# A change to a kernel

A Trainium2 kernel in Tile. Each change is traced through the code before it is run; then its result is given, and at the end why.

## The inputs

From the reference program:

~~~python
D_MODEL = 1024
BATCH = 1
SEQ = 1024
DEPTH = 2
DEC_BATCH = 8
DEC_SEQ = 4
PAST_LEN = 4096
PAGE_SIZE = 128
ATT_HEADS = 8
ATT_KV_HEADS = 2
HEAD_DIM = 64
GROUP = ATT_HEADS // ATT_KV_HEADS
ATT_WIDTH = ATT_HEADS * HEAD_DIM
KV_WIDTH = ATT_KV_HEADS * HEAD_DIM
WINDOW = 128
Q_BLOCK = 128
ROT_DIM = HEAD_DIM // 4
ROPE_THETA = 500000.0
HG_HEADS = 4
HG_DK = 128
HG_DV = 128
HG_KEY_WIDTH = HG_HEADS * HG_DK
HG_VAL_WIDTH = HG_HEADS * HG_DV
HG_CHUNK = 32
MIX_WIDTH = ATT_WIDTH + HG_VAL_WIDTH
IN_WIDTH = ATT_WIDTH + 2 * KV_WIDTH + 2 * HG_KEY_WIDTH + 2 * HG_VAL_WIDTH
D_FF = 4 * D_MODEL
EPS = 1e-6
kernel_name = 'hymba_swa_sink_hgrn2_decoder_step'
_drawn_inputs = setup_inputs
def setup_inputs(seed: int = 0) -> dict:
    key = jax.random.key(seed)
    ks = jax.random.split(key, 16)
    f32 = jnp.float32
    nrm = lambda k, shape: jax.random.normal(k, shape, dtype=f32)
    return {
        'x_prompt': nrm(ks[0], (BATCH, SEQ, D_MODEL)),
        'x_sample': nrm(ks[1], (DEC_BATCH, DEC_SEQ, D_MODEL)),
        'cache_k': nrm(ks[2], (DEPTH, DEC_BATCH, WINDOW, ATT_KV_HEADS, HEAD_DIM)),
        'cache_v': nrm(ks[3], (DEPTH, DEC_BATCH, WINDOW, ATT_KV_HEADS, HEAD_DIM)),
        'state_hgrn': 0.3 * nrm(ks[4], (DEPTH, DEC_BATCH, HG_HEADS, HG_DK, HG_DV)),
        'attn_norm': 1.0 + 0.02 * nrm(ks[5], (DEPTH, D_MODEL)),
        'w_in': nrm(ks[6], (DEPTH, D_MODEL, IN_WIDTH)) * D_MODEL ** -0.5,
        'att_sinks': 0.5 * nrm(ks[7], (DEPTH, ATT_HEADS)),
        'hgrn_lower_bounds': 0.1 * nrm(ks[8], (DEPTH, HG_KEY_WIDTH)),
        'hgrn_out_norm': 1.0 + 0.02 * nrm(ks[9], (DEPTH, HG_DV)),
        'w_o': nrm(ks[10], (DEPTH, MIX_WIDTH, D_MODEL)) * MIX_WIDTH ** -0.5,
        'mlp_norm': 1.0 + 0.02 * nrm(ks[11], (DEPTH, D_MODEL)),
        'w_up': nrm(ks[12], (DEPTH, D_MODEL, D_FF)) * D_MODEL ** -0.5,
        'w_down': nrm(ks[13], (DEPTH, D_FF, D_MODEL)) * D_FF ** -0.5,
        'final_norm': 1.0 + 0.02 * nrm(ks[14], (D_MODEL,)),
    }
def setup_inputs(seed=0):
    import zlib
    import numpy as np
    out = dict(_drawn_inputs(seed))
    spreads = {}
    factors = {'att_sinks': 148.734, 'hgrn_out_norm': 5.361, 'final_norm': 23.164, 'mlp_norm': 4.012}
    for name, (base, spread) in spreads.items():
        noise = np.random.default_rng([zlib.crc32(name.encode()), seed]).standard_normal(out[name].shape)
        drawn = base * np.exp(spread * noise) if base else spread * noise
        out[name] = __import__('jax').numpy.asarray(drawn.astype(out[name].dtype))
    for name, factor in factors.items():
        out[name] = (out[name] * factor).astype(out[name].dtype)
    return out
~~~

## The kernel

This version passes the check below. Parts that the changes do not touch are left out, as marked.

~~~python
import itertools
from contextlib import ExitStack
import concourse.bass as bass
import concourse.tile as tile
from concourse import mybir
from concourse._compat import with_exitstack
F32 = mybir.dt.float32
F32R = mybir.dt.float32r
U8 = mybir.dt.uint8
AF = mybir.ActivationFunctionType
ALU = mybir.AluOpType
AX = mybir.AxisListType
PSUM = bass.MemoryType.PSUM
P = 128
D = 1024
KD = D // P
NP = 1024
NS = 32
T = NP + NS
DEPTH = 2
NB = 8
DFF = 4096
IN_W = 2816
EPS = 1e-6
NEG = -1e30
HALF = [(0, 512), (512, 544)]
CHUNK = [[(0, 512)], [(0, 272), (272, 272)]]
LATENCY = 0.0
STEP = 0.1
SLACK = 6.0
TSW = 1.5
URGENT = 6.0
LP = 2
# ... lines 34 to 37 left out
LO = 0
PER = 1
KEY_E = 'V'
PRD_E = 'G'
QRY_E = 'V'
RAW = 3
E = mybir.EngineType
ENGINES = {E.PE, E.Activation, E.DVE, E.Pool, E.SP}
NPRE = 4
RP = 4
TAIL = [(0, (0, 512)), (1, (0, 352)), (1, (352, 192))]
# ... lines 49 to 54 stand in the diff
@with_exitstack
def tile_hybrid_step(
    ctx: ExitStack, tc: tile.TileContext,
    xt, ck, ckt, cv, st, an, mn, fn, win, wo, wu, wd, sinkb, srow, lbr, onr,
    ident_d, amask_d, smask_d, lmask_d, slmask_d, bmask_d, sel_d, cos_d, sin_d,
    yt, nkp, nvp, nsp, nks, nvs, nss,
):
    nc = tc.nc
    TE = nc.tensor
    clock, slack, port = [0.0], [0.0], [0.0]
# ... lines 65 to 73 stand in the diff
        return lo, lo + 1 + sum((c - 1) * d for d, c in rest), p, p + n
    def conflicts(x, write):
        a = state[key(x)] = [e for e in state.get(key(x), []) if e[1].end is None or e[1].end > clock[0]]
        lo, hi, p, q = extent(x)
        return [op for (l, h, r, t), op, w in a if (write or w) and l < hi and lo < h and r < q and p < t]
    def access(x, write, op):
        state.setdefault(key(x), []).append((extent(x), op, write))
    def ended(ops):
        return all(op.end is not None and op.end <= clock[0] for op in ops)
    def fresh(t, ring, bufs):
        r = rings.setdefault(ring, [])
        r.append(key(t[:, 0:1]))
        if len(r) > bufs:
            state[r[-1]] = [((0, 1 << 30, 0, P), op, False) for _, op, _ in state.get(r.pop(0), [])]
        return t
    def slot(ring, bufs, n=1):
        r = rings.get(ring, [])
        return all(ended(e[1] for e in state.get(k, [])) for k in r[:max(n - bufs + len(r), 0)])
    def there(x):
        return ended(op for _, op, w in state.get(key(x), []) if w)
    class Op:
        def __init__(self, eng, ins, outs, emit, cost, after=(), port=False):
            self.eng, self.emit, self.cost, self.end, self.port = eng, emit, cost, None, port
            self.prio, self.est, self.left, self.wake = clock[0] + slack[0], clock[0], 0, []
            self.seq = next(count)
            for op in {op for x in ins for op in conflicts(x, False)} | {
                    op for x in list(outs) + list(after) for op in conflicts(x, True)}:
                if op.end is None:
                    op.wake.append(self)
# ... lines 103 to 124 left out
    def advance(t):
        while True:
            first, eng = min(((max(e.at, min(op.est for op in e.ready)), i) for i, e in enumerate(engines) if e.ready),
# ... lines 128 to 130 left out
            eng = engines[eng]
            min((op for op in eng.ready if op.est <= first), key=lambda op: (op.prio + eng.extra(op), op.seq)).start(first)
    def drain(keys=None):
        while any(e.ready for e in engines) and (keys is None or any(
                op.end is None for k in keys for _, op, _ in state.get(k, []))):
            advance(advance(clock[0]))
    class Pool:
        def __init__(self, name, side="left"):
            self.guard = tc.tile_pool(name=name, bufs=1, reuse_waits="tile", side=side)
            self.pool, self.keys, self.used = self.guard.__enter__(), [], False
        def tile(self, *args, **kw):
            t = self.pool.tile(*args, **kw)
            self.keys.append(key(t[:, 0:1]))
            return t
# ... lines 145 to 189 left out
    V = Engine(nc.vector, lambda op, out, kw: 0.06 + cols(out if op != "tensor_reduce" else kw["in_"]) * (
        6.3e-3 if op == "reciprocal" else 0.7e-3 if op in ("tensor_scalar", "tensor_copy") else 1.05e-3), 0.13)
    S = Scalar(nc.scalar, act_cost, 0.14)
# ... lines 193 to 197 left out
    def dma(out, in_, after=()):
        own = lambda x: [x] if not x.tensor.name.startswith("o_") else []
        Op(DQ, own(in_), own(out), lambda: nc.sync.dma_start(out=out, in_=in_),
           lambda: 0.05 + cols(out) * out.shape[0] * 4 / 3.6e5, after).func = None
    const = ctx.enter_context(tc.tile_pool(name="const", bufs=1))
    wpool = ctx.enter_context(tc.tile_pool(name="wpool", bufs=2))
    act = ctx.enter_context(tc.tile_pool(name="act", bufs=16))
    psA = ctx.enter_context(tc.tile_pool(name="psA", bufs=2, space=PSUM))
    psM = ctx.enter_context(tc.tile_pool(name="psM", bufs=4, space=PSUM))
    dram = ctx.enter_context(tc.tile_pool(name="dram", bufs=1, space=bass.MemoryType.DRAM))
    ctx.enter_context(tc.manual_schedule(engines=ENGINES))
    def mx(name, own=False):
        tag, bufs = (name, 1) if own else ("mx", 4)
        return fresh(psM.tile([P, 512], F32, tag=tag, name=name, bufs=bufs), tag, bufs)
    def load_const(src, shape, name, dt=F32):
        t = const.tile(list(shape), dt, name=name)
        dma(out=t, in_=src)
        return t
    eps_t = const.tile([P, 1], F32, name="eps_t")
    V.memset(eps_t, EPS)
    qbd = const.tile([P, 2, 4, 2, 4, 4], F32, name="qbd")
    G.memset(qbd, 0.0)
    carry = const.tile([P, 4, P], F32, name="carry")
    ones_r = const.tile([P, P], F32R, name="ones_r")
    V.memset(carry[:, 0], 1.0)
    V.tensor_copy(out=ones_r, in_=carry[:, 0])
    ones = ones_r.bitcast(F32)
    rstd = [const.tile([P, n], F32, name=f"rstd{h}") for h, (_, n) in enumerate(HALF)]
    lmask = const.tile([P, 7 * 128], U8, name="lmask")
# ... lines 227 to 232 stand in the diff
    def tensor(t, out, ins, first, emit):
        wait = [op for x in ins for op in conflicts(x, False)] + (conflicts(out, True) if first else [])
        wait = [op for op in wait if not isinstance(op, Done)]
        while any(op.end is None for op in wait):
            advance(advance(clock[0]))
        clock[0] = max([op.end for op in wait] + [clock[0]]) + t
        advance(clock[0])
        emit()
        op = Done(clock[0] + 0.2 + LATENCY)
        for x in ins:
            access(x, False, op)
        access(out, True, op)
    def mm(out, lhsT, rhs, **kw):
        n, m = cols(rhs), out.shape[0]
        t = max(256, n) * 4.25e-4 + 0.0094 if rhs.dtype == F32R else max(
            0.224 * m / P, n * {64: 1.04e-3, 32: 0.58e-3}.get(m, 1.75e-3))
# ... lines 249 to 251 left out
    class Lane:
        def __init__(self, gens=(), banks=1, slack=0.0):
            self.q, self.done, self.need, self.banks, self.slack = list(gens), 0, [], banks, slack
        def add(self, gen):
            self.q.append(gen)
        def ready(self):
            return self.q and all(there(x) for x in self.need if x is not None) and slot("mx", 4, self.banks)
        def step(self):
            slack[0] = self.slack
            try:
                self.need = next(self.q[0]) or []
# ... lines 263 to 267 left out
    att, hg = Lane(banks=AB, slack=AS), Lane(banks=HB, slack=HS)
    tasks = []
    def spawn(gen):
        tasks.append(Lane([gen]))
        return tasks[-1]
    def run(dense):
        more = True
        while more or tasks or att.q or hg.q:
            t0 = clock[0]
            if more:
                try:
                    next(dense)
# ... lines 280 to 287 left out
                advance(clock[0])
    def view(t, offset, *dims):
        a = t[:, 0:1]
        return bass.AP(a.tensor, a.offset + offset, [list(a.ap[0])] + [list(d) for d in dims])
    def split(src, name, tag, pool, shape, scale=None):
        hi = fresh(pool.tile(shape, F32R, tag=tag, name=name + "h"), tag, 16)
        lo = fresh(pool.tile(shape, F32R, tag=tag, name=name + "l"), tag, 16)
        sc = 1.0 if scale is None else scale
        S.activation(out=hi, in_=src, func=AF.Identity, scale=sc)
        V.scalar_tensor_tensor(
            out=lo, in0=src, scalar=sc, in1=hi.bitcast(F32), op0=ALU.mult, op1=ALU.subtract)
# ... lines 299 to 336 stand in the diff
                    (V if o else G).tensor_tensor(out=lo, in0=raw[:, o:o + 512], in1=hi.bitcast(F32), op=ALU.subtract)
# ... lines 338 to 351 stand in the diff
    def bank(own=True):
        return fresh(psA.tile([P, 512], F32, tag="acc", name="acc"), "acc", 2) if own else mx("acc")
    def part(acc, w, x, k, o=0, n=512):
        for i, (a, b) in enumerate(((0, 0), (0, 1), (1, 0))):
            mm(acc[:, :n], w[k][a], x[k][b][:, o:o + n], start=(k == 0 and i == 0),
               stop=(k == len(w) - 1 and i == 2))
    def product(acc, w, x, o=0, n=512):
        for k in range(len(w)):
            part(acc, w, x, k, o, n)
            if k % PER == PER - 1 and k < len(w) - 1:
                yield
    def dense(w, x, chunk, evac, need=None, acc=None):
        o, n = chunk
        if acc is None:
            while not slot("acc", 2) and not (wide[0] and slot("mx", 4)):
                yield
            acc = bank(slot("acc", 2))
            yield from product(acc, w, x, o, n)
        while need is not None and not rstd_ok[need]:
            yield
        slack[0] = -URGENT
        evac(acc[:, :n], o, n)
        slack[0] = 0.0
        yield
    rstd_ok = [False, False]
    def reciprocal(x):
        n = x.shape[-1]
        for o in range(0, n, n // RP):
            V.reciprocal(out=x[:, o:o + n // RP], in_=x[:, o:o + n // RP])
    class Norm:
        def __init__(self, pool, h, chunks=None, ring=None, direct=0, share=False):
            self.h, self.chunks, self.direct, self.share = h, chunks or CHUNK[h], direct, share
            self.o, self.n = self.chunks[0][0], sum(n for _, n in self.chunks)
            self.ring = ring or (lambda name, bufs, dt=F32: fresh(
                pool.tile([P, 544], dt, tag=name, name=name, bufs=bufs), name, bufs))
            self.ss = []
            rstd_ok[h] = False
        def add(self, k, x):
            x = x[:, self.o:self.o + self.n]
            new = k < 2 or k >= KD + 1 - self.direct
            sq = (self.ring("ss", 2) if k < 2 else self.ring("tmp", 3))[:, :self.n]
            if self.share and k % 2:
                G.tensor_tensor(out=sq, in0=x, in1=x, op=ALU.mult)
            else:
                S.activation(out=sq, in_=x, func=AF.Square)
            if new:
                self.ss.append(sq)
            else:
                (V if k % 2 or self.share else G).tensor_tensor(out=self.ss[k % 2], in0=self.ss[k % 2], in1=sq, op=ALU.add)
        def finish(self):
            ss, h = self.ss, self.h
            if not self.direct:
                V.tensor_tensor(out=ss[1], in0=ss[0], in1=ss[1], op=ALU.add)
                hi, lo = (self.ring("tmp", 3, F32R)[:, :self.n] for _ in range(2))
                S.activation(out=hi, in_=ss[1], func=AF.Copy)
                V.tensor_tensor(out=lo, in0=ss[1], in1=hi.bitcast(F32), op=ALU.subtract)
                ss = [hi, lo]
            yield ss
            for o, n in self.chunks:
                ps = mx("ssp")
                for i, t in enumerate(ss):
                    mm(ps[:, :n], ones if self.direct else ones_r, t[:, o - self.o:o - self.o + n], start=(i == 0), stop=(i == len(ss) - 1))
                S.activation(out=rstd[h][:, o:o + n], in_=ps[:, :n], func=AF.Sqrt, scale=1.0 / D, bias=eps_t)
                reciprocal(rstd[h][:, o:o + n])
            rstd_ok[h] = True
    def make_xg(xt, g, h, k):
        return split(xt[k][h], f"xg{h}", f"A{h}", act, [P, HALF[h][1]], scale=g[:, k:k + 1])
    poolR = Pool("init", "right")
    W = Weights()
    for l in range(DEPTH):
        for h in range(2):
# ... lines 423 to 435 stand in the diff
    W.last = W.index[DEPTH - 1, "down", NG - 1, 0, 0]
    def x_tiles(pool):
        return [[pool.tile([P, n], F32, name=f"xT{k}_{h}", tag=f"xT{k}_{h}") for h, (_, n) in enumerate(HALF)]
                for k in range(KD)]
    poolR.used = True
    xT0 = x_tiles(poolR)
    def load_x(k, h):
        base, n = HALF[h]
        dma(out=xT0[k][h], in_=xt[k, :, base:base + n])
    an_t = load_const(an, [P, DEPTH, KD], "an_t")
    W.load(2, [lambda: load_x(0, 0)])
    load_x(1, 0)
    W.load(2, [lambda: load_x(2, 0)])
    W.reach(1, V)
    for k in range(3, KD):
        load_x(k, 0)
    W.load()
    W.reach(2)
    lb_in = load_const(lbr, [P, DEPTH, 4], "lb_in")
    ident = load_const(ident_d, [P, P], "ident")
    lm_t = poolR.tile([P, 7 * 128], F32, name="lm_t", tag="lm_t")
    dma(out=lm_t, in_=lmask_d)
    G.tensor_copy(out=lmask, in_=lm_t)
    on_t = load_const(onr, [P, DEPTH], "on_t")
    slack[0] = 10.0
    for k in range(KD):
        load_x(k, 1)
    amask = load_const(amask_d, [P, 6 * P], "amask")
    sink_t = load_const(sinkb, [P, DEPTH, 4, 2], "sink_t")
# ... lines 465 to 468 left out
    mn_t = load_const(mn, [P, DEPTH, KD], "mn_t")
    fn_t = load_const(fn, [P, KD], "fn_t")
    slm_t = poolR.tile([NS, 2, 16], F32, name="slm_t", tag="slm_t")
    dma(out=slm_t, in_=slmask_d)
    G.tensor_copy(out=slmask, in_=slm_t)
    slack[0] = 0.0
    nsink = const.tile([P, DEPTH, 4, 2], F32, name="nsink")
    V.tensor_scalar(out=nsink, in0=sink_t, scalar1=-1.0, scalar2=None, op0=ALU.mult)
    nsrow = const.tile([P, DEPTH], F32, name="nsrow")
    V.tensor_scalar(out=nsrow, in0=srow_t, scalar1=-1.0, scalar2=None, op0=ALU.mult)
# ... lines 479 to 482 left out
    V.tensor_tensor(out=pmx, in0=lb_in[:, 0, :], in1=lb_in[:, 1, :], op=ALU.max)
    for l in range(DEPTH):
        V.tensor_tensor(out=pe[:, l, :], in0=lb_in[:, l, :], in1=pmx, op=ALU.subtract)
    S.activation(out=pe, in_=pe, func=AF.Exp)
    V.tensor_tensor(out=pmx, in0=pe[:, 0, :], in1=pe[:, 1, :], op=ALU.add)
    V.reciprocal(out=pmx, in_=pmx)
    for l in range(DEPTH):
        V.tensor_tensor(out=pe[:, l, :], in0=pe[:, l, :], in1=pmx, op=ALU.mult)
    V.tensor_tensor(out=pmx, in0=pe[:, 0, :], in1=pe[:, 1, :], op=ALU.add)
    for l in range(DEPTH):
        cum = pe[:, 0, :] if l == 0 else pmx
        V.tensor_tensor(out=lb[:, l, :], in0=cum, in1=pe[:, 0, :], op=ALU.subtract)
    V.tensor_scalar(out=lb, in0=lb, scalar1=0.0, scalar2=None, op0=ALU.max)
    V.tensor_scalar(out=om, in0=lb, scalar1=-1.0, scalar2=1.0, op0=ALU.mult, op1=ALU.add)
    def start(xg, tH):
        ring = lambda name, bufs: tH({"ss": "mixH", "tmp": "gt"}[name], 2)
        pre = [bank(b < 2) for b in range(NPRE)]
        def operands(h):
            for k in range(KD):
                if h:
                    yield [xT0[k][h]]
                    slack[0] = 10.0
                xg[h].append(make_xg(xT0, an_t[:, 0], h, k))
                if h == 0:
                    if k == 0:
                        norm = Norm(None, h, ring=ring, direct=1, share=True)
                    norm.add(k, xT0[k][h])
                slack[0] = 0.0
            if h:
                while not rstd_ok[0]:
                    yield
                norm = Norm(None, h, ring=ring, direct=1, share=True)
                slack[0] = 10.0
                for k in range(KD):
                    norm.add(k, xT0[k][h])
                slack[0] = 0.0
                poolR.used = False
# ... lines 520 to 526 stand in the diff
        spawn(wait(need, first))
        spawn(second)
        for b in range(2, NPRE):
            yield from product(pre[b], W.get((0, 0, *ORDER[0][b])), xg[0])
            yield
        return pre
    def wait(need, gen):
        yield need
        yield from gen
    def mixer(l, xg, pre, before):
        poolH, poolA = Pool(f"hg{l}"), None
        att0, hg0 = att.done, hg.done
        def tile_of(pool):
            def t(tag, bufs=1, shape=None, name=None, dt=F32):
                return fresh(pool().tile(shape or [P, 544], dt, tag=tag, name=name or tag, bufs=bufs), tag, bufs)
# ... lines 542 to 544 left out
        if l == 0:
            pre = yield from start(xg, tH)
        mixhl = [[None] * KD, [None] * KD]
        spilled, free = [[], []], [False, False]
        def split_mix(k, h, t):
            n = HALF[h][1]
            mixhl[h][k] = split(t[:, :n], f"mx{h}", f"A{h}", act, [P, n])
        samples = []
        def load_mix(k, h):
            base, n = HALF[h]
            t = tH("mixH", 2, name="mixL")
            dma(out=t[:, :n], in_=mixd[l][k, :, base:base + n], after=samples if h == 1 and k < 4 else ())
            split_mix(k, h, t)
        def spill_mix(k, h, t, n):
            base = HALF[h][0]
# ... lines 560 to 575 left out
        def attention(h, m, q):
# ... lines 577 to 579 left out
            def scores(cc):
# ... lines 581 to 584 left out
                banks = [mx("sps").rearrange("p (c s) -> p c s", c=2) for _ in range(2)]
# ... lines 586 to 593 left out
                for j, sps in enumerate(banks):
                    p_ = tA("pr", 4, [P, 2, 256])
                    pr.append(p_)
                    for i, lo in enumerate(lows):
                        V.tensor_tensor_reduce(
                            out=p_[:, i, lo:], in0=sps[:, i, lo:],
                            in1=view(amask, (2 * cc + (3 - cc) * i) * P + lo, [1, 256 - lo]),
                            scale=0.125, scalar=NEG, op0=ALU.add, op1=ALU.max, accum_out=mxs[:, j, i:i + 1])
# ... lines 602 to 725 left out
        def hgrn(h, hd, s):
            base, n = HALF[h]
# ... lines 728 to 804 left out
            kt = tH("kt", 1, [P, 4, P])
# ... lines 806 to 820 left out
            ss = tH("S", 1, [P, 4, P])
# ... lines 822 to 886 left out
        for h in range(2):
            base, n = HALF[h]
# ... lines 889 to 968 left out
            for i, (kind, m) in enumerate(ORDER[h]):
# ... lines 970 to 984 left out
                def ev(ps, o, w):
                    V.tensor_tensor(out=z[:, o:o + w], in0=ps, in1=rstd[h][:, o:o + w], op=ALU.mult)
# ... lines 987 to 1027 left out
                elif kind == "h":
# ... lines 1029 to 1031 left out
                    def chain(h=h, m=m, s=s):
                        yield [s["q"], s["k"]]
                        yield from hgrn(h, m, s)
                    hg.add(chain())
                elif kind == "i":
                    zuse[-1] = spawn(hv_work(z, s))
                elif kind == "g":
                    gt = tH("gt", 2)
                    S.activation(out=gt[:, :n], in_=z[:, :n], func=AF.Sigmoid)
                    V.scalar_tensor_tensor(out=gt[:, :n], in0=z[:, :n], scalar=on_t[:, l:l + 1], in1=gt[:, :n],
                                           op0=ALU.mult, op1=ALU.mult)
                    s["gt"] = gt
            set_free(h)
        def finish_att():
            while att.done - att0 < 8:
                yield
            poolA.close()
        def finish_hg():
            while hg.done - hg0 < 8 or states[-1].q:
                yield
            poolH.close()
        def half1_done():
            while None in mixhl[0]:
                yield
        return finish_att, finish_hg, half1_done, mixhl
    def main():
        xg, pre, before = [[], []], [], poolR
        for l in range(DEPTH):
            finish_att, finish_hg, half1_done, mixhl = yield from mixer(l, xg, pre, before)
            yield from half1_done()
            pre = []
            while len(pre) < 2 and att.done < 8 * l + 8:
# ... lines 1064 to 1070 stand in the diff
            xT = x_tiles(poolX)
            ldt = lambda: fresh(poolX.tile([P, 544], F32, tag="tmp", name="xl", bufs=1), "xl", 1)
            wide[0] = False
# ... lines 1074 to 1080 stand in the diff
                    for m in range(KD):
                        while len(got) <= m:
                            yield
                        norm.add(m, got[m])
# ... lines 1085 to 1091 stand in the diff
                    def ev(ps, o, w_):
                        V.tensor_tensor(out=xT[m][h][:, o:o + w_], in0=ps, in1=xl[:, o:o + w_], op=ALU.add)
# ... lines 1094 to 1132 stand in the diff
                if last and l == DEPTH - 1:
                    order = [(0, m, hc) for hc in TAIL for m in range(KD)]
                    W.split_last()
                elif last:
                    order = [(i, m, hc) for i in range(2) for m in range(KD) for hc in cs if hc[0] == i]
                for rep, m, (h, chunk) in order:
                    base, n = HALF[h]
# ... lines 1140 to 1147 stand in the diff
            def after(h, chunk, m):
                o, n = chunk
                c = slice(o, o + n)
                if l < DEPTH - 1:
# ... lines 1152 to 1158 stand in the diff
                    base, n = HALF[h]
                    dma(out=xd[l + 1][m, :, base:base + n], in_=xT[m][h])
                    if m == KD - 1:
                        spawn(norms[h].finish())
# ... lines 1163 to 1169 stand in the diff
                    yield from norm.finish()
                    slack[0] = 4.0 if i < 2 else 0.0
                    t0, per = HALF[h][0] + o, 544 // n
                    for k0 in range(0, KD, per):
                        ks = range(k0, min(k0 + per, KD))
                        y = fresh(act.tile([P, 544], F32, tag="A1", name="y"), "A1", 16)
                        for j, k in enumerate(ks):
                            yk = y[:, j * n:(j + 1) * n]
                            if k % 3 == 1:
                                G.tensor_tensor(out=yk, in0=xT[k][h][:, c], in1=rstd[h][:, c], op=ALU.mult)
                            else:
                                V.scalar_tensor_tensor(out=yk, in0=xT[k][h][:, c], scalar=fn_t[:, k:k + 1],
                                                       in1=rstd[h][:, c], op0=ALU.mult, op1=ALU.mult)
                        dma(out=yt[k0:ks[-1] + 1, :, t0:t0 + n].rearrange("k p t -> p k t"),
                            in_=y[:, 0:len(ks) * n].rearrange("p (k t) -> p k t", t=n))
                    slack[0] = 0.0
                if m % 3 == 1:
# ... lines 1187 to 1205 stand in the diff
                yield from product(pre[0], W.get((l + 1, 0, *ORDER[0][0])), xg[0])
                yield
            while tasks or poolU.busy():
                yield
            poolU.close()
        poolX.close()
    run(main())
    drain()
def _order():
    import numpy as np
    p = np.arange(1024).reshape(2, 4, 128)
    return np.concatenate([p[:, :2], p[:, 2:, ::-1]], axis=1).reshape(-1)
def _constants():
# ... lines 1219 to 1222 left out
    own, rev = np.where(c <= r, 0.0, NEG), np.where(c >= r, 0.0, NEG)
    nr, rn = np.where(c + r >= 127, 0.0, NEG), np.where(c + r <= 127, 0.0, NEG)
    amask = np.concatenate([rn, own, nr, rev, own, rev], axis=1).astype(f)
# ... lines 1226 to 1228 left out
    for g in range(2):
        ok = (new // 4 == row_b + 4 * g) & (new % 4 <= row_t)
        sm.append(np.concatenate([np.where(c >= row_t, 0.0, NEG), np.where(ok, 0.0, NEG)], axis=1))
    smask = np.stack(sm, axis=1).astype(f)
    lm = np.zeros((128, 7, 2, 64), f)
    for i, L in enumerate(LEVELS):
# ... lines 1235 to 1254 left out
    return dict(ident=np.eye(128, dtype=f), amask=amask, smask=smask, lmask=lm.reshape(128, -1), slmask=slm, bmask=bm, sel=sel, cos=cos, sin=sin)
def kernel(**inputs):
# ... lines 1257 to 1263 left out
    for kind, m in ORDER[0]:
# ... lines 1265 to 1298 left out
    got = _run(nc, [arrays], core_ids=[0]).results[0]
# ... lines 1300 to 1308 left out
~~~

## The check

Each version is built for the chip and then run in the instruction-level simulator with its race detector on. The run must end, and the outputs must be finite and agree with the reference within bounds. A version can fail by a data race, a semaphore race, a deadlock, NaN or inf, wrong values, a read of memory that it has not written, or a refusal by the build. The simulator fills memory that was never written with NaN and refuses most reads of bytes that still belong to an earlier tile. Tile gives a tile its slot at its first write; tiles of one tag take their slots in the order in which the code first writes them, while other ready work may be reordered; a deadlock over slots is found when the kernel is built.

## Change 1, to the kernel above

~~~diff
--- before.py
+++ after.py
@@ -49,6 +49,8 @@
 LEVELS = [1, 2, 4, 8, 16, 32, 64]
 SWAP = [*range(8, 16), *range(8), *range(16, 32)]
 FG = 4
+WINO = [("A11", "B11"), ("S3", "T3"), ("S2", "T2"), ("A12", "B21"), ("S1", "T1"), ("S4", "B22"), ("A22", "T4")]
+MORD = [0, 4, 1, 5, 2, 6, 3, 7]
 NG = DFF // (P * FG)
 UNIT = KD * P
 ORDER = [[('f', 0), ('h', 0), ('i', 0), ('k', 0), ('v', 0), ('q', 0), ('f', 1), ('g', 0), ('h', 1), ('i', 1), ('q', 1), ('g', 1), ('q', 2), ('f', 2), ('h', 2), ('i', 2), ('q', 3), ('g', 2), ('f', 3), ('h', 3), ('i', 3), ('g', 3)], [('k', 0), ('v', 0), ('i', 0), ('q', 0), ('f', 0), ('h', 0), ('g', 0), ('q', 1), ('f', 1), ('h', 1), ('q', 2), ('i', 1), ('g', 1), ('f', 2), ('q', 3), ('h', 2), ('g', 2), ('i', 2), ('f', 3), ('h', 3), ('g', 3), ('i', 3)]]
@@ -65,9 +67,9 @@
     state, rings, engines, count = {}, {}, [], itertools.count()
     def key(x):
         n = x.tensor.name
-        return (n, x.offset) if n.startswith(("xd", "mixd")) else n
+        return (n, x.offset) if n.startswith(("xd", "mixd", "ud")) else n
     def extent(x):
-        if x.tensor.name.startswith(("xd", "mixd")):
+        if x.tensor.name.startswith(("xd", "mixd", "ud")):
             return 0, 1, 0, 1
         (step, n), rest = x.ap[0], x.ap[1:]
         lo, p = x.offset % step, x.offset // step
@@ -227,6 +229,7 @@
     slmask = const.tile([NS, 2, 16], U8, name="slmask")
     xd = [xt] + [dram.tile([KD, P, T], F32, name=f"xd{l}") for l in range(1, DEPTH)]
     mixd = [dram.tile([KD, P, T], F32, name=f"mixd{l}") for l in range(DEPTH)]
+    ud = [dram.tile([DFF // P, P, T], F32, name=f"ud{l}") for l in range(DEPTH)]
     class Done:
         def __init__(self, end):
             self.end = end
@@ -299,38 +302,69 @@
         return hi, lo
     class Weights:
         def __init__(self):
-            self.src, self.index, self.raw, self.parts = [], {}, [], []
-            self.last = 1 << 30
+            self.src, self.raw, self.until, self.units, self.index, self.parts = [], [], [], [], {}, []
+            self.last, self.s2 = 1 << 30, None
         def add(self, key, src, kt):
-            self.index[key] = len(self.src)
-            self.src.append((src, kt))
+            self.index[key] = len(self.units)
+            self.until.append(len(self.units))
+            self.units.append((2, kt, [len(self.src)]))
+            self.src.append(src)
+        def add_pair(self, key, *srcs):
+            n = len(self.units)
+            for i, (piece, *_) in enumerate(WINO):
+                self.index[(*key, i)] = n + i
+                self.units.append((1, piece, [len(self.src), len(self.src) + 1]))
+            self.until += [n + 5, n + 6]
+            self.src += srcs
         def load(self, cut=1, then=()):
             raw = fresh(wpool.tile([P, UNIT], F32, tag="wraw", name="wraw", bufs=RAW), "wraw", RAW)
-            n, src = UNIT // cut, self.src[len(self.raw)][0]
+            n, src = UNIT // cut, self.src[len(self.raw)]
             self.raw.append(raw)
             for i in range(cut):
                 dma(out=raw[:, i * n:(i + 1) * n], in_=src[:, i * n:(i + 1) * n])
                 for f in then[i:i + 1]:
                     f()
+        def may_load(self):
+            i = len(self.raw)
+            return i < len(self.src) and (i < RAW or self.until[i - RAW] < len(self.parts))
         def split(self, eng):
             j = len(self.parts)
-            raw, kt = self.raw[j], self.src[j][1]
-            hi, lo = (fresh(wpool.tile([P, UNIT], F32R, tag=t, name=t, bufs=3), t, 3) for t in ("whi", "wlo"))
-            n = UNIT // kt
-            self.parts.append([(hi[:, k * n:(k + 1) * n], lo[:, k * n:(k + 1) * n]) for k in range(kt)])
+            _, kind, raws = self.units[j]
             slack[0] = SLACK if j > NPRE else 0.0
-            for n, f in ((UNIT // 2 if j < 2 else UNIT, lambda c: S.activation(out=hi[:, c], in_=raw[:, c], func=AF.Copy)),
-                         (UNIT // LP, lambda c: eng.tensor_tensor(out=lo[:, c], in0=raw[:, c],
-                                                                  in1=hi[:, c].bitcast(F32), op=ALU.subtract))):
-                for o in range(0, UNIT, n):
-                    f(slice(o, o + n))
+            tiles = lambda: [fresh(wpool.tile([P, 512], F32R, tag=t, name=t, bufs=6), t, 6) for t in ("whi", "wlo")]
+            def two(hi, lo, x):
+                S.activation(out=hi, in_=x, func=AF.Copy)
+                eng.tensor_tensor(out=lo, in0=x, in1=hi.bitcast(F32), op=ALU.subtract)
+            if isinstance(kind, str):
+                a11, a12, a21, a22 = (self.raw[r][:, o:o + 512] for r in raws for o in (0, 512))
+                hi, lo = tiles()
+                combine = lambda out, x, y, op=ALU.subtract: eng.tensor_tensor(out=out, in0=x, in1=y, op=op)
+                if kind == "S3":
+                    combine(a21, a11, a21)
+                elif kind == "S2":
+                    self.s2 = fresh(wpool.tile([P, 512], F32, tag="ws", name="ws", bufs=1), "ws", 1)
+                    combine(self.s2, a22, a21)
+                elif kind == "S1":
+                    combine(a11, self.s2, a11, ALU.add)
+                elif kind == "S4":
+                    combine(a12, a12, self.s2)
+                two(hi, lo, dict(S3=a21, S2=self.s2, S4=a12, A12=a12, A22=a22).get(kind, a11))
+                self.parts.append([(hi[:, c:c + P], lo[:, c:c + P]) for c in range(0, 512, P)])
+            else:
+                n, parts = UNIT // kind, []
+                for o in range(0, UNIT, 512):
+                    hi, lo = tiles()
+                    two(hi, lo, self.raw[raws[0]][:, o:o + 512])
+                    parts += [(hi[:, c:c + n], lo[:, c:c + n]) for c in range(0, 512, n)]
+                self.parts.append(parts)
             slack[0] = 0.0
         def split_last(self):
             n = UNIT // FG
-            while len(self.parts) < len(self.src):
-                if len(self.raw) == len(self.parts):
+            while len(self.parts) < len(self.units):
+                r = self.units[len(self.parts)][2][0]
+                if len(self.raw) == r:
                     self.load()
-                raw, parts = self.raw[len(self.parts)], []
+                raw, parts = self.raw[r], []
                 for o in range(0, UNIT, 512):
                     hi, lo = (fresh(act.tile([P, 512], F32R, tag="A0", name="wl"), "A0", 16) for _ in range(2))
                     S.activation(out=hi, in_=raw[:, o:o + 512], func=AF.Copy)
@@ -338,14 +372,18 @@
                     parts += [(hi[:, c:c + n], lo[:, c:c + n]) for c in range(0, 512, n)]
                 self.parts.append(parts)
         def reach(self, j, eng=V):
-            while len(self.parts) <= min(j, self.last - 1, len(self.src) - 1):
-                while len(self.raw) <= len(self.parts):
+            while len(self.parts) <= min(j, self.last - 1, len(self.units) - 1):
+                while len(self.raw) <= self.units[len(self.parts)][2][-1]:
                     self.load()
                 self.split(eng)
-        def get(self, key, b=0, ahead=2):
+        def get(self, key, b=0, room=6, oldest=None):
             j = self.index[key]
-            self.reach(j + ahead)
-            while len(self.raw) < min(len(self.parts) + RAW, len(self.src)):
+            i, n = j if oldest is None else oldest, 0
+            while i < len(self.units) and n + self.units[i][0] <= room:
+                n += self.units[i][0]
+                i += 1
+            self.reach(i - 1)
+            while self.may_load():
                 self.load()
             return [tuple(t[:, b * P:(b + 1) * P] for t in p) for p in self.parts[j]]
     wide = [False]
@@ -423,13 +461,11 @@
             for kind, m in ORDER[h]:
                 W.add((l, h, kind, m), win[l, ORDER[0].index((kind, m))], KD)
         for h in range(2):
-            for m in range(KD):
+            for m in MORD:
                 W.add((l, h, "o", m), wo[l, m], KD)
-        f = 0
+        for p in range(NG * FG // 2):
+            W.add_pair((l, "up", p), wu[l, 2 * p], wu[l, 2 * p + 1])
         for g in range(NG):
-            while f < min((g + 1) * FG + 1, NG * FG):
-                W.add((l, "up", f), wu[l, f], KD)
-                f += 1
             for rep in range(2 if g == NG - 1 and l < DEPTH - 1 else 1):
                 for u in range(4):
                     W.add((l, "down", g, rep, u), wd[l, g, u], FG)
@@ -520,7 +556,7 @@
             yield from norm.finish()
         first, second = operands(0), operands(1)
         need = next(first)
-        ws = [W.get((0, 0, *ORDER[0][b]), 0, 1) for b in range(2)]
+        ws = [W.get((0, 0, *ORDER[0][b]), 0, 4) for b in range(2)]
         for k in range(KD):
             for b in range(2):
                 part(pre[b], ws[b], xg[0], k)
@@ -1064,7 +1100,7 @@
                 while not slot("acc", 2):
                     yield
                 pre.append(bank())
-                yield from product(pre[-1], W.get((l, 0, "o", len(pre) - 1)), mixhl[0])
+                yield from product(pre[-1], W.get((l, 0, "o", MORD[len(pre) - 1])), mixhl[0])
                 yield
             yield from finish_att()
             poolX = Pool(f"x{l}", "right")
@@ -1074,7 +1110,7 @@
             xg2 = []
             def o_proj(h):
                 base, n = HALF[h]
-                norm, got = Norm(poolU, h) if h else None, []
+                norm, got = Norm(poolU, h, ring=uring) if h else None, []
                 def late():
                     while not rstd_ok[0]:
                         yield
@@ -1085,7 +1121,7 @@
                     yield from norm.finish()
                 if h:
                     spawn(late())
-                for m in range(KD):
+                for m in MORD:
                     w = W.get((l, h, "o", m))
                     xl = ldt()
                     dma(out=xl[:, :n], in_=xd[l][m, :, base:base + n])
@@ -1094,39 +1130,152 @@
                     for chunk in CHUNK[h]:
                         yield from dense(w, mixhl[h], chunk, ev, None, pre.pop(0) if pre else None)
                     got.append(xT[m][h])
+                    if h and m >= 4:
+                        sums(1, m - 4)
                 if h:
-                    xg2.append([make_xg(xT, mn_t[:, l], h, k) for k in range(KD)])
+                    more_sums(1)
+            wino = [{}, {}]
+            tsum = {}
+            def slots(h, names, tag, bufs, pool):
+                n = HALF[h][1]
+                for t in names:
+                    wino[h][t] = [fresh(pool.tile([P, n], F32R, tag=f"{tag}{h}", name=f"x{h}{t}", bufs=bufs), f"{tag}{h}", bufs)
+                                  for _ in range(4)]
+            def operand(h, t):
+                c = HALF[h][1] // 2
+                return [(x[:, 0:c], x[:, c:2 * c]) for x in wino[h][t]]
+            def two(h, t, k, src, scale=None):
+                hi, lo = operand(h, t)[k]
+                if scale is None:
+                    S.activation(out=hi, in_=src, func=AF.Copy)
+                    V.tensor_tensor(out=lo, in0=src, in1=hi.bitcast(F32), op=ALU.subtract)
+                else:
+                    S.activation(out=hi, in_=src, func=AF.Identity, scale=scale)
+                    V.scalar_tensor_tensor(out=lo, in0=src, scalar=scale, in1=hi.bitcast(F32), op0=ALU.mult, op1=ALU.subtract)
+            def gain(k):
+                return mn_t[:, l, k:k + 1]
+            def quarters(h, k):
+                c = HALF[h][1] // 2
+                return [xT[j][h][:, o:o + c] for j in (k, k + 4) for o in (0, c)]
+            def sums(h, k):
+                if not k:
+                    slots(h, ("B11", "T3", "T2"), "B", 12, poolU)
+                c = HALF[h][1] // 2
+                x11, x12, x21, x22 = quarters(h, k)
+                two(h, "B11", k, x11, gain(k))
+                if k % 2 == 0:
+                    tsum[h] = fresh(poolU.tile([P, 544], F32, tag="ts", name="ts", bufs=3), "ts", 3)
+                t1 = tsum[h, k] = tsum[h][:, k % 2 * 272:k % 2 * 272 + c]
+                V.tensor_tensor(out=t1, in0=x12, in1=x11, op=ALU.subtract)
+                S.activation(out=t1, in_=t1, func=AF.Identity, scale=gain(k))
+                b12 = utile("p1")[:, :c]
+                S.activation(out=b12, in_=x12, func=AF.Identity, scale=gain(k))
+                for t, y, f in (("T3", b12, b12), ("T2", t1, utile("U2")[:, :c])):
+                    V.scalar_tensor_tensor(out=f, in0=x22, scalar=gain(k + 4), in1=y, op0=ALU.mult, op1=ALU.subtract)
+                    two(h, t, k, f)
+            def more_sums(h):
+                slots(h, ("B21", "T1", "B22", "T4"), "A", 16, act)
+                for k in range(4):
+                    two(h, "B21", k, quarters(h, k)[2], gain(k + 4))
+                for k in range(4):
+                    two(h, "T1", k, tsum[h, k])
+                for k in range(4):
+                    two(h, "B22", k, quarters(h, k)[3], gain(k + 4))
+                for k in range(4):
+                    _, _, x21, x22 = quarters(h, k)
+                    f = ldt()[:, :x21.shape[-1]]
+                    V.tensor_tensor(out=f, in0=x21, in1=x22, op=ALU.subtract)
+                    V.scalar_tensor_tensor(out=f, in0=f, scalar=gain(k + 4), in1=tsum[h, k], op0=ALU.mult, op1=ALU.add)
+                    two(h, "T4", k, f)
+            def utile(t, dt=F32):
+                return fresh(poolU.tile([P, 544], dt, tag=t, name=t, bufs=1), t, 1)
+            turn = dict(ss=itertools.cycle(("u12", "u22")), tmp=itertools.cycle(("u11", "u21")))
+            def uring(name, bufs, dt=F32):
+                return utile(next(turn[name]), dt)
             yield from o_proj(0)
             yield from finish_hg()
             poolU = Pool(f"mlp{l}")
-            norm = Norm(poolU, 0)
-            xg2.append([])
-            for k in range(KD):
-                xg2[0].append(make_xg(xT, mn_t[:, l], 0, k))
-                norm.add(k, xT[k][0])
+            norm = Norm(poolU, 0, ring=uring)
+            for k in range(4):
+                sums(0, k)
+                for m in (k, k + 4):
+                    norm.add(2 * k + (m > k), xT[m][0])
             spawn(norm.finish())
+            more_sums(0)
             yield from o_proj(1)
-            wide[0] = True
             us = {}
-            def up(i, hs=(0, 1)):
-                if i not in us:
-                    us[i] = tuple(fresh(poolU.tile([P, T], F32R, tag=t, name=t, bufs=5), t, 5) for t in ("uh", "ul"))
-                uh, ul = us[i]
-                w = W.get((l, "up", i), 0, 1 if i < 2 else 2)
-                for h in hs:
-                    base, n = HALF[h]
-                    def ev(ps, o, w_):
-                        c = slice(base + o, base + o + w_)
-                        r = fresh(poolU.tile([P, 544], F32, tag="tmp", name="ur", bufs=3), "tmp", 3)[:, :w_]
-                        V.scalar_tensor_tensor(out=r, in0=ps, scalar=0.0, in1=rstd[h][:, o:o + w_],
-                                               op0=ALU.max, op1=ALU.mult)
-                        S.activation(out=r, in_=r, func=AF.Square)
-                        S.activation(out=uh[:, c], in_=r, func=AF.Copy)
-                        V.tensor_tensor(out=ul[:, c], in0=r, in1=uh[:, c].bitcast(F32), op=ALU.subtract)
-                    for chunk in CHUNK[h]:
-                        yield from dense(w, xg2[h], chunk, ev, h)
+            def load_u(f):
+                tag, bufs, pool = ("A", 16, act) if (f + 8) % 14 < 8 else ("B", 12, poolU)
+                us[f] = []
+                slack[0] = SLACK
+                for h, (base, n) in enumerate(HALF):
+                    hi, lo = (fresh(pool.tile([P, n], F32R, tag=f"{tag}{h}", name=f"u{p}", bufs=bufs), f"{tag}{h}", bufs)
+                              for p in "hl")
+                    r = fresh(poolU.tile([P, 544], F32, tag="ts", name="ur", bufs=3), "ts", 3)[:, :n]
+                    dma(out=r, in_=ud[l][f, :, base:base + n], after=[ud[l][f, :, base + n // 2:base + n]])
+                    V.scalar_tensor_tensor(out=r, in0=r, scalar=0.0, in1=rstd[h], op0=ALU.max, op1=ALU.mult)
+                    S.activation(out=r, in_=r, func=AF.Square)
+                    S.activation(out=hi, in_=r, func=AF.Copy)
+                    V.tensor_tensor(out=lo, in0=r, in1=hi.bitcast(F32), op=ALU.subtract)
+                    us[f].append((hi, lo))
+                slack[0] = 0.0
+            def up():
+                pairs = NG * FG // 2
+                steps = [(0, h, i) for h, i in [(0, i) for i in range(6)] + [(1, 0), (1, 1), (1, 2), (0, 6)] + [
+                    (1, i) for i in range(3, 7)]]
+                steps += [(p, h, i) for p in range(1, pairs) for i in range(7) for h in range(2)]
+                units = [W.index[l, "up", p, i] for p, _, i in steps]
+                banks, tiles = {}, {}
+                for n, (p, h, i) in enumerate(steps):
+                    base, width = HALF[h]
+                    c = width // 2
+                    w, x = W.get((l, "up", p, i), oldest=min(units[n:n + 20])), operand(h, WINO[i][1])
+                    while not slot("acc", 2) and not slot("mx", 4):
+                        yield
+                    acc = banks[h, i] = bank(slot("acc", 2))[:, :c]
+                    for k in range(4):
+                        part(acc, w, x, k, 0, c)
+                        if k < 3:
+                            yield
+                    def tile_(t):
+                        if (p, t) not in tiles:
+                            tiles[p, t] = utile(t)
+                        return tiles[p, t][:, 272 * h:272 * h + c]
+                    def add(t, ps, y):
+                        V.tensor_tensor(out=tile_(t), in0=ps, in1=tile_(y), op=ALU.add)
+                    def put(t):
+                        o = (int(t[2]) - 1) * c
+                        dma(out=ud[l][2 * p + int(t[1]) - 1, :, base + o:base + o + c], in_=tile_(t))
+                    while i >= 2 and not rstd_ok[1]:
+                        yield
+                    slack[0] = -URGENT
+                    if i == 0:
+                        S.activation(out=tile_("p1"), in_=acc, func=AF.Copy)
+                    elif i == 2:
+                        add("U2", acc, "p1")
+                        add("u21", banks[h, 1], "U2")
+                    elif i == 3:
+                        add("u11", acc, "p1")
+                        put("u11")
+                    elif i == 4:
+                        add("u12", acc, "U2")
+                        add("u22", acc, "u21")
+                        put("u22")
+                    elif i == 5:
+                        add("u12", acc, "u12")
+                        put("u12")
+                    elif i == 6:
+                        add("u21", acc, "u21")
+                        put("u21")
+                    slack[0] = 0.0
+                    if p == pairs - 1 and h == 1 and i < 3:
+                        load_u(2 * i)
+                        load_u(2 * i + 1)
+                    yield
             def down(g):
                 last = g == NG - 1
+                while len(us) < min(FG * g + 14, NG * FG):
+                    load_u(len(us))
                 xu = [us[g * FG + i] for i in range(FG)]
                 cs = [(h, c) for h in range(2) for c in CHUNK[h]]
                 order = [(0, m, hc) for m in range(KD) for hc in cs]
@@ -1140,8 +1289,7 @@
                     w = W.get((l, "down", g, rep, m // 2), m % 2)
                     def ev(ps, o, w_):
                         V.tensor_tensor(out=xT[m][h][:, o:o + w_], in0=xT[m][h][:, o:o + w_], in1=ps, op=ALU.add)
-                    x = [(uh[:, base:base + n], ul[:, base:base + n]) for uh, ul in xu]
-                    yield from dense(w, x, chunk, ev)
+                    yield from dense(w, [u[h] for u in xu], chunk, ev)
                     if last:
                         after(h, chunk, m)
             norms = {}
@@ -1152,7 +1300,7 @@
                     if o + n < HALF[h][1]:
                         return
                     if m == 0:
-                        norms[h] = Norm(poolU, h)
+                        norms[h] = Norm(poolU, h, ring=uring)
                         xg[h] = []
                     xg[h].append(make_xg(xT, an_t[:, l + 1], h, m))
                     norms[h].add(m, xT[m][h])
@@ -1163,7 +1311,7 @@
                     return
                 i = TAIL.index((h, chunk))
                 if m == 0:
-                    norms[i] = Norm(poolU, h, [chunk], direct=3 if i == 2 else 0, ring=None if i < 2 else (
+                    norms[i] = Norm(poolU, h, [chunk], direct=3 if i == 2 else 0, ring=uring if i < 2 else (
                         lambda name, bufs: fresh(act.tile([P, 544], F32, tag="A1", name=name), "A1", 16)))
                 norms[i].add(m, xT[m][h])
                 def fin(norm):
@@ -1187,19 +1335,10 @@
                     S.activation(out=xT[m][h][:, c], in_=xT[m][h][:, c], func=AF.Identity, scale=fn_t[:, m:m + 1])
                 if m == KD - 1:
                     spawn(fin(norms[i]))
-            yield from up(0, (0,))
-            yield from up(1, (0,))
-            yield from up(0, (1,))
-            yield from up(1, (1,))
-            for i in range(2, FG):
-                yield from up(i)
+            yield from up()
+            wide[0] = True
             for g in range(NG):
-                if g < NG - 1:
-                    yield from up((g + 1) * FG)
                 yield from down(g)
-                if g < NG - 1:
-                    for i in range(1, FG):
-                        yield from up((g + 1) * FG + i)
             wide[0] = False
             if l < DEPTH - 1:
                 pre, before = [bank()], poolX
~~~

### Trace

1. Hunks in order.
 - `WINO`, `MORD`: seven weight/operand pairs per pair of up blocks, and the o-projection order.
 - `key`/`extent`: DRAM `ud*` is keyed by offset. `ud` is new DRAM `[32, P, T]` per layer.
 - `Weights`: units of size 1 or 2, `whi`/`wlo` become `[P, 512]` with 6 slots, `ws` has 1, and `wraw` is edited in place.
 - Registration: `add_pair`, `MORD`.
 - `start` and `pre`: `W.get` arguments.
 - `o_proj`: `uring`, `sums`, `more_sums`. Tags `B0/B1` (12), `A0/A1` (16), `ts` (3), `p1`, `U2`, `u11`..`u22` (1 each).
 - `load_u`, `up()`: PSUM from `acc` (2) or `mx` (4), products spilled to `ud`, then reloaded.
 - `down`, `after`: operands from `us`, norms on `uring`. The tail calls `up()` once.

2. Is the algebra right? `combine(a21, a11, a21)` gives S3 = A11-A21. S2 = `a22 - a21` = A22-A11+A21. S1 = S2 + A11 = A21+A22. S4 = A12-S2. Order A11, S3, S2, A12, S1, S4, A22 overwrites a21, a11, a12 only after the plain pieces were split. T1 = x12-x11, T3 = B22-B12, T2 = B22-T1. "T4" is (B21-B22)+T1 = B21-T2, the negative of the usual T4. Evacuation: U2 = P1+S2T2; u21 = S3T3+U2; u11 = A12B21+P1; u12 = S1T1+U2 then +S4B22; u22 = S1T1+u21; u21 += A22·(B21-T2). The flipped sign is matched by the plus. Values hold.

3. Do the layouts agree? `raw[:, 0:512]` of source 2p holds k 0..3, so A rows are f blocks and columns are the k halves. `quarters` gives x11, x12 from k and x21, x22 from k+4. `put("u12")` takes row `2p+0`, `o = c`. Consistent, with c = 256 and 272, and 272 fits a 512-column bank.

4. Weight slots. At n=0 of `up`, `oldest` is unit 0 and room 6 admits units 0..5, filling 6 `whi`. Steps h0 i0..5 then h1 i0..2 free 0, 1, 2. At n=9 (0,6) the oldest remaining is 3, so 3..8 are allowed and unit 6 has taken a freed slot. `until` = n+5 and n+6 matches the last readers of each raw (S4, and A22). `reach` splits in order, so a raw is reloaded only behind its readers. `ws` is next written in the following pair, after S1 and S4. Nothing stuck here.

5. `ud` ordering. `load_u` reads key `base`, and `after=` names the key at `base + n // 2`; `put` writes exactly those two offsets. Both writers are therefore queued in front of the read. Ordered.

6. Rings for `us`. `(f + 8) % 14 < 8`: f=0..5 B, 6..13 A, 14..19 B, 20..27 A, 28..31 B. `down(0)` loads to 13; `down(1)` loads 14..17 over 0..3, already used; `down(4)` loads 28, 29 over 14, 15, used by g=3. At g=7 the A ring is dead, so `split_last` and `make_xg` may take it. During the last pair, `load_u(0..5)` follow i=0, 1, 2 at h=1, when B11, T3, T2 in turn have had their last reader. The B tiles' first writes go k by k, in a different order from their creation; the slots come from a free pool, so four freed B11 slots serve four new tiles. Closes.

7. Norm scratch. `late()` may still hold `u11`..`u22` when `up` starts. `while i >= 2 and not rstd_ok[1]: yield` precedes every write of those tags; `p1` at i=0 is only `sums` scratch, already read. Closes.

8. PSUM banks in `up`. The i=1 product is not evacuated at its own step; no branch handles `i == 1`. It is read at i=2 by `add("u21", banks[h, 1], "U2")`. Does anything keep that bank out of reuse meanwhile? `slot("acc", 2)` looks only at recorded ops of the oldest ring tile, and `tensor` records `Done(clock[0] + 0.2 + LATENCY)`, so an unread product counts as free 0.2 µs after its last matmul.

9. First pair, p=0: steps h0 i0, i1, i2. With `acc` throughout, the ring goes [i0, i1], then i2 replaces i0, whose copy to `p1` was issued. i1 is read at that step's evacuation. Only two tiles are open, so this works; h1's i0, i1, i2 run likewise.

10. Middle pair, p=1: `for i in range(7) for h in range(2)` gives (0,i0), (1,i0), (0,i1), (1,i1), (0,i2). Each step is 12 matmuls of at least 256·4.25e-4+0.0094 or 0.118 µs, near 1.4 to 1.5 µs. An urgent copy of about 0.3 µs has normally ended one step later. The ring: [h0i0, h1i0]; h0i1 takes h0i0's slot; h1i1 takes h1i0's; ring [h0i1, h1i1], neither read. At (0,i2), `slot("acc", 2)` examines h0i1: its matmuls ended a whole step ago, so it returns true, and `bank(True)` makes a third `acc` tile although `mx` has room.

11. What then orders the engines? The first matmul of h0i2 needs an `acc` slot. Both belong to h0i1 and h1i1, whose only readers are issued later. The reader of h0i1 adds `tile_("U2")`, and U2 is `add("U2", acc, "p1")` with `acc` = h0i2. So h0i2 waits for the release of h0i1, which waits on U2, which waits on h0i2. The cycle is closed and no other release can break it.

12. Could timing avoid it? If h0i1 goes to `mx` because a copy lagged, h1i1 goes to `acc`, then h0i2 follows, and (1,i2) meets the oldest tile h1i1 unread: the same cycle. If h1i1 alone lands in `mx`, the pair escapes. The choice repeats for 15 pairs in two layers, and `acc` is preferred whenever free, so escaping everywhere is unlikely. The Engine class bodies are left out, but the printed costs leave V well under the PE's time.

13. Remaining places: `after` and `TAIL` take `uring` with the same shapes; the last layer's direct norm still uses A1. An SBUF total cannot be formed from the printed lines.

14. Weighing: algebra, layouts, weight slots, DRAM order and operand rings hold. The fault is the held i=1 bank, which `slot` treats as free with two heads interleaved over two `acc` slots. The forecast is a slot deadlock, found as the kernel is built, at the second pair of the first layer's up projection.

Verdict before the run: it deadlocks (chance of passing: 14 in 100).

### Result

The version deadlocked.

~~~text
DeadlockException: Deadlock detected!
Tile acc_6621 (needed by I-6623, InstMatmult from kernel.py::252) is waiting for a slot of tag 'acc' (without tag= or offset=, a tile's tag is its name) of pool 'psA' (bufs=2); all of that tag's slots are held by acc_6589, acc_6605.
If the tiles on a line above must be live at the same time, raise bufs= for their tag or give some of them another tag.
  line 1436, in kernel: with tile.TileContext(nc) as tc:
~~~

## Trying a fix

Steps 10 and 11 found this: `acc_6621` is the third `acc` tile, taken at half 0, i=2, while `acc_6589` and `acc_6605` hold the unread i=1 products of both halves in the two slots of `psA`. Keeping i=1 and i=2 of one half adjacent, as in the first pair, supplies the missing order.

~~~diff
--- before.py
+++ after.py
@@ -1224,5 +1224,6 @@
                 steps = [(0, h, i) for h, i in [(0, i) for i in range(6)] + [(1, 0), (1, 1), (1, 2), (0, 6)] + [
                     (1, i) for i in range(3, 7)]]
-                steps += [(p, h, i) for p in range(1, pairs) for i in range(7) for h in range(2)]
+                steps += [(p, h, i) for p in range(1, pairs) for h, i in [(0, 0), (1, 0), (0, 1), (0, 2), (1, 1), (1, 2)] + [
+                    (h, i) for i in range(3, 7) for h in range(2)]]
                 units = [W.index[l, "up", p, i] for p, _, i in steps]
                 banks, tiles = {}, {}
~~~

Between a held i=1 product and its reader only one further product is taken, so the held tile is never the oldest of two `acc` tiles, nor of four `mx` tiles. Units 1 and 2 alternate once, but `oldest` keeps unit 1 until half 1 has used it, and six weight slots cover 1 to 6. The `load_u` calls still follow the last readers of B11, T3 and T2. What remains is a hidden fault in `down`, the tail or a race. Chance of passing: 77 in 100.

The patched version passed the check.

The pass confirms that keeping i=1 and i=2 of one half adjacent removes the cycle; the patched version was not run on a chip. It cures the fault for the check: U2 no longer waits behind two unread products. The two halves no longer alternate over i=1 and i=2 in the later pairs, while i=0 and i=3 to 6 still do. The held i=1 tile can be the oldest of two `acc` tiles once i=2 has its bank; it is safe because it is not the oldest when that bank is taken, and its reader is issued before the next product is taken. That the message shows half 0 at i=2 remains likely, since it names no step.

## Why change 1 failed

The deciding rule is Tile's slot rule: a tag's slot frees only after its tile's last access, read or write, and when all of the tag's slots are held, their readers may not all depend on the tile waiting for a slot. The kernel's own `slot` test cannot see a reader not yet issued. Before the change, `dense` called `evac` on each bank it had filled before it took another, so no product of the up projection stayed open across a later one.

On a chip. The build stops while the instructions are being ordered, so no program exists and nothing reaches a chip.

The trace in hindsight. The forecast was right, and by the real cause: steps 8, 10 and 11 decided it. Step 12 is false in "meets the oldest tile h1i1 unread: the same cycle". There the slots hold h1i1 and h0i2; h0i2's reader `add("U2", acc, "p1")` does not need h1i1, so its slot frees for (1,i2) under the free pool that step 6 itself assumes. Step 10's copy of "about 0.3 µs" rested on left-out costs, as did the claim that escape is unlikely. The result settles the doubt about timing: both `acc` slots were held. It does not show which pair stopped. Step 14's "two heads interleaved" misnames the index: `h` runs over `HALF`, the two token halves; its argument is otherwise unaffected. The patched version's pass bears out the other parts that step 14 lists, as far as the check reaches.

To carry over. When a tile is kept while later tiles of its tag are taken, check that the tag's slots can never all be held by tiles whose readers need a tile still waiting for a slot, and check whether the kernel's own free test sees a reader not yet issued.
